# A change to a kernel

A Trainium2 kernel in raw Bass. Each change is traced through the code before it is run; then its result is given, and at the end why.

## The inputs

From the reference program:

~~~python
D_MODEL = 1024
BATCH = 1
SEQ = 256
DEPTH = 4
N_MIXERS = 3
N_MEM = 256
GRID_W = 64
HEAD_DIM = 64
ROPE_THETA = 10000.0
LN_EPS = 1e-5
RMS_EPS = 1e-6
MASK_VALUE = -1e30
FNET_GROUPS = 4
GQA_Q_HEADS = D_MODEL // HEAD_DIM
GQA_KV_HEADS = GQA_Q_HEADS // 4
Q_BLOCK = 128
DIL_PAIRS = ((128, 1), (512, 4), (2048, 16))
DIL_GROUPS = len(DIL_PAIRS)
DIL_HEADS = D_MODEL // HEAD_DIM
DIL_WIDTH = DIL_GROUPS * DIL_HEADS * HEAD_DIM
MEM_HEADS = 4
MEM_WIDTH = MEM_HEADS * HEAD_DIM
BRANCH_WIDTH = D_MODEL
INNER = BRANCH_WIDTH + MEM_WIDTH
TAIL = INNER + MEM_WIDTH
COLS_A = TAIL
COLS_B = GQA_Q_HEADS * HEAD_DIM + 2 * GQA_KV_HEADS * HEAD_DIM + TAIL
COLS_C = 3 * DIL_WIDTH + TAIL
N_LAYERS_A = (DEPTH + 2) // 3
N_LAYERS_B = (DEPTH + 1) // 3
N_LAYERS_C = DEPTH // 3
DEEPNORM_ALPHA = (2.0 * DEPTH) ** 0.25
DEEPNORM_BETA = (8.0 * DEPTH) ** -0.25
DEPTH_2 = 2
CHUNK = 128
D_MIX = D_MODEL
GMLP_HEADS = 4
GMLP_HEAD_DIM = 64
GMLP_W = GMLP_HEADS * GMLP_HEAD_DIM
SSD_HEADS = 6
def setup_inputs(seed=0):
    out = dict(first_inputs(seed))
    for name, value in second_inputs(seed + 1).items():
        if name != "x":
            out[name + "_2"] = value
    return out
def setup_inputs(seed=0):
    import zlib
    import numpy as np
    out = dict(_drawn_inputs(seed))
    spreads = {}
    factors = {'mem': 2.999,
     'w_mem_kv': 2.778,
     'q_norm_g': 8.0,
     'k_norm_g': 8.0,
     'gmlp_v_norm_g_2': 21.351,
     'gmlp_b_s_2': 8.0,
     'ssd_conv_b_2': 2.865,
     'ssd_norm_g_2': 4.023,
     'mla_q_norm_g_2': 8.0,
     'mla_kv_norm_g_2': 8.0,
     'final_norm_g_2': 22.465,
     'norm_mlp_g_2': 2.864}
    for name, (base, spread) in spreads.items():
        noise = np.random.default_rng([zlib.crc32(name.encode()), seed]).standard_normal(out[name].shape)
        drawn = base * np.exp(spread * noise) if base else spread * noise
        out[name] = __import__('jax').numpy.asarray(drawn.astype(out[name].dtype))
    for name, factor in factors.items():
        out[name] = (out[name] * factor).astype(out[name].dtype)
    return out
~~~

## The kernel

This version passes the check below. Parts that the changes do not touch are left out, as marked.

~~~python
from contextlib import ExitStack
import numpy as np
import concourse.bass as bass
from concourse import mybir
F32 = mybir.dt.float32
F32R = mybir.dt.float32r
I32 = mybir.dt.int32
ACT = mybir.ActivationFunctionType
ALU = mybir.AluOpType
AX = mybir.AxisListType
P = 128
S = 256
NB = S // P
D = 1024
# ... lines 15 to 47 left out
RAW_SLOTS = 3
SPLIT_SLOTS = 3
# ... lines 50 to 53 left out
CONST_AT = {}
def constants():
    t = token_order()
    parts = []
    def put(name, a):
# ... lines 59 to 61 left out
        CONST_AT[name] = (sum(x.shape[1] for x in parts), a.shape[1])
        parts.append(a)
    put("ident", np.eye(P))
# ... lines 65 to 80 left out
    put("axial_cos", np.concatenate([rc, cc], 1))
# ... lines 82 to 96 left out
    n_kept = sum(x.shape[1] for x in parts)
# ... lines 98 to 100 left out
    return np.ascontiguousarray(np.concatenate(parts, 1).astype(np.float32)), n_kept
def build(nc, A, out):
    _, n_kept = constants()
    with ExitStack() as ctx:
        def sb(name, shape, dt=F32):
            return ctx.enter_context(nc.sbuf_tensor(name, shape, dt))
        w_raw = sb("w_raw", [P, RAW_SLOTS, UNIT])
        w_hi = sb("w_hi", [P, SPLIT_SLOTS, UNIT], F32R)
        w_lo = sb("w_lo", [P, SPLIT_SLOTS, UNIT], F32R)
# ... lines 110 to 113 left out
        const = sb("const", [P, n_kept])
# ... lines 115 to 119 left out
        mkT = mem_kv[:, 0, :].rearrange("p (a m) -> p a m", a=2)
        mv = mem_kv[:, 1, :].rearrange("p (b n) -> p b n", b=NB)
        N_COL_A, N_COL_B = 80, 106
        col_a = sb("col_a", [P, N_COL_A])
# ... lines 124 to 132 left out
        bank = [ctx.enter_context(nc.psum_tensor(f"bank{i}", [P, 512], F32)) for i in range(8)]
        def K(name):
            at, n = CONST_AT[name]
            return const[:, at:at + n]
        ident = K("ident")
        class Steps:
            def __init__(self, name):
                self.sem = ctx.enter_context(nc.semaphore(name))
# ... lines 141 to 199 left out
        split_hi = Steps("split_hi")
        z_gated = Steps("z_gated")
        state_in = Steps("state_in")
        mixer_out = Steps("mixer_out")
        row_out = Steps("row_out")
        vector_step = Steps("vector_step")
# ... lines 206 to 211 stand in the diff
        rows_b_loaded = ctx.enter_context(nc.semaphore("rows_b_loaded"))
        ws_loaded = ctx.enter_context(nc.semaphore("ws_loaded"))
        gf_loaded = ctx.enter_context(nc.semaphore("gf_loaded"))
        stored = ctx.enter_context(nc.semaphore("stored"))
        units = []
        unit_done = {}
# ... lines 218 to 229 left out
        x_in = view(0, NB, D)
        mem_in = view(4096, NB, D)
        const_once = view(6144, 4 * HALF)
        rows_a = arena[0:N_COL_A, 7300:7300 + P]
# ... lines 234 to 264 left out
        tables_at = CONST_AT["dft_tok"][0]
        decay = const[:, tables_at:tables_at + NB * SSD_H * P].rearrange("p (i t) -> p i t", t=P)
# ... lines 267 to 270 left out
        assert CONST_AT["mla_cos"][0] >= tables_at + NB * SSD_H * P
# ... lines 272 to 284 left out
        def ln_cols(i):
            if i == 0:
                return col_a[:, 0:8], col_a[:, 8:16]
            return col_a[:, 16 + 8 * (i - 1):24 + 8 * (i - 1)], col_a[:, 48 + 8 * (i - 1):56 + 8 * (i - 1)]
# ... lines 289 to 302 left out
        block = ctx.enter_context(nc.Block())
# ... lines 304 to 309 left out
        C_EARLY_GATES = (4, 0, 1, "qm")
        C_PAIRS = [("d", 0, b) for b in range(NB)] + [("d", 1, b) for b in range(NB)] + [("d", 2, b) for b in range(NB)] + [("d", 3, b) for b in range(NB)]
# ... lines 312 to 352 left out
        def _(pe):
            def unit(source):
# ... lines 355 to 357 left out
                slot, (_, kts, n) = u % SPLIT_SLOTS, source
# ... lines 359 to 363 left out
            def hT(k, b=None):
                cols = slice(0, S) if b is None else slice(b * P, (b + 1) * P)
                return h_hi[:, k, cols], h_lo[:, k, cols]
            def rT(k, b=None):
                cols = slice(0, S) if b is None else slice(b * P, (b + 1) * P)
                return r_hi[:, k, cols], r_lo[:, k, cols]
# ... lines 370 to 381 left out
            def feature_major(key, b, source, act, reader=act_read, hidden=None, between=None):
# ... lines 383 to 387 left out
                _, kts, n = source
# ... lines 389 to 401 left out
            def token_major(keys, banks, sources, act, reader=act_read, hidden=None, opened=True, closed=True, between=None):
# ... lines 403 to 408 left out
                for s, source in enumerate(sources):
                    u, w = unit(source)
                    _, kts, n = source
# ... lines 412 to 428 left out
            def transposes(key, b, ins, reader, width=P):
# ... lines 430 to 433 left out
                for n, a in enumerate(ins):
                    i = nc.tensor.transpose(o[0:a.shape[1], n * width:n * width + P], a, ident)
                i.then_inc(product_done.sem, product_done.next(key))
            def hidden_from_rows(L, b0):
                for b in range(NB):
                    for j in range(4):
                        if b == 0:
                            pe.wait_ge(rows_normal.sem, rows_normal.at((L, 0, j // 2)))
                            if b0 + j in left:
                                pe.wait_ge(*left[b0 + j])
                            left[b0 + j] = tiles_read.after((L, "zt", j))
                        elif j < 2:
                            pe.wait_ge(rows_normal_v.sem, rows_normal_v.at(L))
                        else:
                            pe.wait_ge(rows_normal.sem, rows_normal.at((L, 1, 1)))
                        for m in range(2):
                            k = 2 * j + m
                            i = nc.tensor.transpose(bank[b0 + j][:, m * S + b * P:m * S + (b + 1) * P], z[:, b, k * P:(k + 1) * P], ident)
                        if b == NB - 1:
                            i.then_inc(product_done.sem, product_done.next((L, "zt", j)))
            def turn_rows(L, b, js=range(4)):
                for j in js:
# ... lines 456 to 462 left out
                    left[n_b] = (tiles_scaled if b == 0 and j != 1 else tiles_read).after((L, "zt", b, j))
                    for k in (2 * j, 2 * j + 1):
                        i = nc.tensor.transpose(bank[n_b][:, k % 2 * P:(k % 2 + 1) * P], z[:, b, k * P:(k + 1) * P], ident)
                    i.then_inc(product_done.sem, product_done.next((L, "zt", b, j)))
            def turn_last(L, b, js):
                for j in js:
# ... lines 469 to 472 left out
                    if b == 0:
                        if 4 + j in left:
                            pe.wait_ge(*left[4 + j])
                        left[4 + j] = (tiles_scaled if j % 2 else tiles_read).after((L, "zt", j))
                    for m in range(2):
                        k = 2 * j + m
                        i = nc.tensor.transpose(bank[4 + j][:, m * S + b * P:m * S + (b + 1) * P], z[:, b, k * P:(k + 1) * P], ident)
                    if b == 1:
                        i.then_inc(product_done.sem, product_done.next((L, "zt", j)))
            def turn_x(L, j):
                pe.wait_ge(*left[4 + j])
                left[4 + j] = act_read.after(("x", j))
                for b in range(NB):
                    for m in range(2):
                        i = nc.tensor.transpose(bank[4 + j][:, b * S + m * P:b * S + (m + 1) * P], tile_place(j)[:, m * S + b * P:m * S + (b + 1) * P], ident)
# ... lines 488 to 510 left out
            def stream_tiles(L, added, n):
                for j in (2 * n, 2 * n + 1):
                    if 4 + j in left:
                        pe.wait_ge(*left[4 + j])
                    left[4 + j] = tiles_read.after((L, "zt", j))
                    for b in range(NB):
                        pe.wait_ge(dve_read.sem, dve_read.at((*added, n, b)))
                        for m in range(2):
                            k = 2 * j + m
                            i = nc.tensor.transpose(bank[4 + j][:, m * S + b * P:m * S + (b + 1) * P], x[:, b, k * P:(k + 1) * P], ident)
                    i.then_inc(product_done.sem, product_done.next((L, "zt", j)))
# ... lines 522 to 534 left out
            def out_unit(L, i, n, k0, kts, bs=range(NB), turned=None):
                if bs[0] == 0:
                    open_unit[L, n, k0] = unit(rows_of(A["w_out"][i], k0 * P, kts, n * 512, 512))
                u, w = open_unit[L, n, k0]
                for b in bs:
                    for k in range(kts):
                        if n == 0 and b == 0 and k % 2 == 0:
                            pe.wait_ge(r_ready.sem, r_ready.at((L, (k0 + k) // 2)))
                        m = mm3(bank[2 * n + b][:, :], rT(k0 + k, b), [a[:, k, :] for a in w], False, k0 + k == 7)
                        if turned is not None and k == 1:
                            turned(L, 0, (0, 1))
                    if k0 == 4:
                        m.then_inc(product_done.sem, product_done.next((L, "wo", n, b)))
                    elif b == NB - 1:
# ... lines 549 to 554 stand in the diff
                           [mem_in[:, b, k * P:(k + 1) * P] for k in (2 * j, 2 * j + 1) for b in range(NB)], r_ready)
            pe.wait_ge(rows_a_loaded, 16 * ROW_A_DMAS)
# ... lines 557 to 566 stand in the diff
            left[5] = act_read.after(("mem", "v"))
            o = bank[5]
            for b in range(NB):
                for k in range(KT):
# ... lines 571 to 576 stand in the diff
                    pe.wait_ge(rows_b_loaded, 16 * ROW_B_DMAS)
                    if 2 in left:
                        pe.wait_ge(*left[2])
                    left[2] = act_read.after(("cols", "b"))
                    nc.tensor.transpose(bank[2][:, 0:N_COL_B], rows_b, ident[0:N_COL_B, 0:N_COL_B])\
                        .then_inc(product_done.sem, product_done.next(("cols", "b")))
                if kind == "a":
                    w = A["w_in_a"][j]
                    def spectrum():
                        if j == 0:
                            pe.wait_ge(consts_loaded, 32)
# ... lines 588 to 614 left out
                    def pair_scores(q):
                        if q == 0:
                            pe.wait_ge(act_read.sem, act_read.at((L, "qm")))
# ... lines 618 to 621 left out
                        for b in range(NB):
                            for par in range(2):
                                rows = slice(64 * par, 64 * par + 64)
                                i = nc.tensor.matmul(bank[4 + par][:, b * S:(b + 1) * S], qmT[rows, q, b * P:(b + 1) * P], mkT[rows, q, :], start=True, stop=True)
# ... lines 626 to 633 left out
                    def pair_values(q):
# ... lines 635 to 640 left out
                        for k in range(2):
                            for par in range(2):
                                i = nc.tensor.matmul(bank[B_OUT_BANK][64 * par:64 * par + 64, q * S:(q + 1) * S], mv[:, k, (2 * q + par) * DH:(2 * q + par + 1) * DH],
# ... lines 644 to 649 left out
                    feature_major((L, "qm"), A_QM_BANK[j], rows_of(w, 0, KT, INNER, MEM_W), hT, hidden=L if j == 0 else None)
# ... lines 651 to 677 left out
                elif kind == "b":
                    w = A["w_in_b"][0]
# ... lines 680 to 707 left out
                    def pair_scores(q):
                        kind, p = B_PAIRS[q]
                        if q == 0:
                            pe.wait_ge(act_read.sem, act_read.at((L, "qm")))
# ... lines 712 to 718 left out
                        for b in range(NB):
                            for par in range(2):
                                rows = slice(64 * par, 64 * par + 64)
                                qT_, kT_ = (b_qmT[rows, p, :], mkT[rows, p, :]) if kind == "m" else (bqT[rows, p, :], bkT[rows, p // 2, :])
# ... lines 723 to 799 left out
                else:
# ... lines 801 to 848 left out
                    def pair_scores(q):
                        kind, p, b = C_PAIRS[q]
                        if kind == "m":
                            if p == 0:
                                pe.wait_ge(gate_read.sem, gate_read.at((L, "qm")))
# ... lines 854 to 873 left out
                    def pair_turned(q):
                        for par in range(2):
                            pe.wait_ge(probs_scaled.sem, probs_scaled.at((L, q, par)))
                            pr = c_slot(q, par)
                            cols = [b * S + k * P for k in range(2) for b in range(NB)] if C_PAIRS[q][0] == "m" else [k * P for k in range(4)]
# ... lines 879 to 992 left out
            for l in range(2):
# ... lines 994 to 1161 left out
                def mix_out(n, kh, bs=range(NB)):
                    if bs[0] == 0:
                        open_unit[L, n, kh] = unit(rows_of(A["w_out_2"][l], kh * 512, 4, n * 512, 512))
# ... lines 1165 to 1239 left out
                def up(e):
                    for u in range(2):
                        feature_major((L, "up", e, u), (2 * e + u) % 4,
                                      rows_of(A["mlp_w1_2"][l], 0, KT, (2 * e + u) * 256, 256), hT,
                                      hidden=(L, "mlp") if e + u == 0 else None,
                                      between=(lambda: stream_tiles((L, "mlp"), (L, "wo"), 1)) if e + u == 0 else None)
                def down(e):
                    for u in range(2):
                        pe.wait_ge(r_ready.sem, r_ready.at((L, "up", e, u)))
                    for n in range(2):
                        token_major([(L, "dn", n, b) for b in range(NB)], [4 + 2 * n, 5 + 2 * n],
                                    [rows_of(A["mlp_w2_2"][l], e * 512, 4, n * 512, 512)],
# ... lines 1252 to 1260 left out
        def _(sp):
            def load_unit(u):
                source, kts, n = units[u]
                dst = w_raw[:, u % RAW_SLOTS, 0:kts * n].rearrange("p (k n) -> p k n", k=kts)
                if len(source.shape) == 3:
                    sp.dma_start(dst, source).then_inc(w_loaded[u % RAW_SLOTS], 16)
                else:
# ... lines 1268 to 1284 stand in the diff
                a = A[nm]
                flat = a.rearrange("l n -> (l n)") if len(a.shape) == 2 else a.rearrange("l k n -> (l k n)")
                n = flat.shape[0] // P
                sp.dma_start(rows_b[at:at + n, :], flat.rearrange("(k p) -> k p", p=P)).then_inc(rows_b_loaded, 16)
                at += n
            at = 0
            for nm in ("q_norm_g", "k_norm_g", "gmlp_v_norm_g_2", "ssd_dt_bias_2", "ssd_a_log_2", "ssd_d_2"):
                flat = A[nm].rearrange("l n -> (l n)")
                n = flat.shape[0]
                sp.dma_start(row[:, at:at + n], flat.partition_broadcast(P)).then_inc(rows_b_loaded, 16)
                at += n
# ... lines 1296 to 1301 stand in the diff
                        sp.dma_start(ws_raw, A["gmlp_w_s_2"][l].rearrange("h t s -> t h s")).then_inc(ws_loaded, 16)
            sp.wait_ge(product_done.sem, product_done.at(("d1", "co", 1)))
            sp.dma_start(gf, A["final_norm_g_2"].partition_broadcast(P)).then_inc(gf_loaded, 16)
            for b in range(NB):
                sp.wait_ge(row_out.sem, row_out.at(b))
                sp.dma_start(out[0, b * P:(b + 1) * P, :], z[:, b, :]).then_inc(stored, 16)
            sp.wait_ge(stored, 16 * NB)
        @block.gpsimd
        def _(pool):
            at = 0
            for a in (A["ln_in_g"], A["ln_in_b"], A["ln_g"], A["ln_b"]):
# ... lines 1313 to 1317 left out
        def _(act):
            def round_unit(u):
                _, kts, n = units[u]
                act.wait_ge(w_loaded[u % RAW_SLOTS], 16 * sum(len(units[n][0].shape) - 2 for n in range(u % RAW_SLOTS, u + 1, RAW_SLOTS)))
                if u >= SPLIT_SLOTS:
                    act.wait_ge(product_done.sem, product_done.at(unit_done[u - SPLIT_SLOTS]))
                nc.scalar.activation(w_hi[:, u % SPLIT_SLOTS, 0:kts * n], w_raw[:, u % RAW_SLOTS, 0:kts * n], ACT.Copy).then_inc(w_rounded.sem, w_rounded.next(u))
            def round_weights(key, ahead=SPLIT_SLOTS):
                for u in range(w_rounded.made, min(N_UNITS, product_done.unit[key] + 1 + ahead)):
                    round_unit(u)
            def evac(key, dst, src, func=ACT.Copy, scale=1.0, bias=0.0, ahead=SPLIT_SLOTS):
                round_weights(key, ahead)
                act.wait_ge(product_done.sem, product_done.at(key))
                args = {} if func == ACT.Copy else {"bias": bias}
                nc.scalar.activation(dst, src, func, scale=scale, **args).then_inc(act_read.sem, act_read.next(key))
            def flat2(a):
                return a.rearrange("p a b -> p (a b)")
            def hidden_hi(L, nxt, tiles, tiles_there):
                for j in range(4):
                    act.wait_ge(tiles_there.sem, tiles_there.at((L, "zt", j)))
                    nc.scalar.activation(flat2(h_hi[:, 2 * j:2 * j + 2, :]), tiles[:, j % 2, :], ACT.Copy)\
# ... lines 1339 to 1341 left out
            def half_hi(nxt, b, j, there):
                act.wait_ge(there.sem, there.made if there is tiles_scaled else there.at((L, "zt", b, j)))
# ... lines 1344 to 1348 left out
            def spectrum(L, j, g):
                round_weights((L, "f1", g, 0), 1)
# ... lines 1351 to 1354 left out
            def hidden_halves_hi(L, nxt, gain, shift):
                fourier = nxt[0] == "a"
                normal_rows(L, 0, 0)
                for j in (0, 2, 3):
# ... lines 1359 to 1361 left out
                    act.wait_ge(product_done.sem, product_done.at((L, "zt", 0, j)))
# ... lines 1363 to 1366 left out
                    ins.then_inc(tiles_scaled.sem, tiles_scaled.next((L, "zt", 0, j)))
                    half_hi(nxt, 0, j, tiles_scaled)
                    if j == 0:
                        half_hi(nxt, 0, 1, tiles_read)
                        round_weights((L, "zt", 1, 0), 1)
                if fourier:
                    normal_rows(L, 1, 0)
                    normal_rows(L, 1, 1)
                for j in range(4):
                    if fourier:
# ... lines 1377 to 1400 stand in the diff
                    evac(("cols", "b"), col_b[:], bank[2][:, 0:N_COL_B])
                if kind == "a":
                    def pair_exp(q):
                        round_weights((L, "s", q, 1), SPLIT_SLOTS - 1)
                        for par in range(2):
                            act.wait_ge(product_done.sem, product_done.at((L, "s", q, par)))
                            act.wait_ge(row_max.sem, row_max.at((L, q, par)))
# ... lines 1408 to 1412 left out
                    def pair_turned(q):
                        for par in range(2):
                            if q:
                                act.wait_ge(product_done.sem, product_done.at((L, "o", q - 1)))
                            evac((L, "t", q, par), probT[:, par, :], bank[B_TURN_BANK[par]][:, :], ahead=1)
                    def gate_silu(u):
                        round_weights((L, "gate", u), SPLIT_SLOTS - 1)
                        act.wait_ge(product_done.sem, product_done.at((L, "gate", u)))
                        nc.scalar.activation(flat2(gate[:, 2 * u:2 * u + 2, :]), bank[A_GATE_BANK[u]][:, :], ACT.Silu).then_inc(gate_read.sem, gate_read.next((L, "gate", u)))
                        round_weights((L, "gate", u))
                    evac((L, "qm"), flat2(qmT), bank[A_QM_BANK[j]][:, :], scale=0.125)
# ... lines 1424 to 1434 left out
                elif kind == "b":
                    def tokens(c):
                        for b in range(NB):
                            round_weights((L, "p", c, b), 1)
# ... lines 1439 to 1444 left out
                        round_weights((L, "p", c, 1))
                    def turn_q(t0):
                        for t in (t0, t0 + 1):
                            evac((L, "qt", t), flat2(bqT[:, 2 * t:2 * t + 2, :]), bank[B_TURN_BANK[t % 2]][:, :], scale=0.125, ahead=1)
                    def heads(q):
                        if 2 <= q < len(B_PAIRS) + 2:
                            for par in range(2):
                                round_weights((L, "t", q - 2, par), 0)
                                if q >= 3:
                                    act.wait_ge(product_done.sem, product_done.at(b_out_key(L, q - 3)))
                                evac((L, "t", q - 2, par), probT[:, par, :], bank[B_TURN_BANK[par]][:, :], ahead=0)
                        if q < len(B_PAIRS):
                            round_weights((L, "s", q, 1), SPLIT_SLOTS - 1)
# ... lines 1458 to 1468 left out
                    def gate_raw(u, b, func=ACT.Copy):
                        round_weights((L, "gate", u), 1)
                        act.wait_ge(product_done.sem, product_done.at((L, "gate", u)))
                        nc.scalar.activation(flat2(gate[:, 2 * u:2 * u + 2, :]), bank[b][:, :], func).then_inc(gate_read.sem, gate_read.next((L, "gate", u)))
                    def silu(u):
                        act.wait_ge(gate_read.sem, gate_read.at((L, "gate", u + 1)))
                        nc.scalar.activation(flat2(gate[:, 2 * u:2 * u + 4, :]), flat2(gate[:, 2 * u:2 * u + 4, :]), ACT.Silu).then_inc(gate_ready.sem, gate_ready.next((L, u)))
                    tokens(2)
                    tokens(0)
                    evac((L, "qm"), flat2(b_qmT), bank[1][:, :], scale=0.125, ahead=1)
                    heads(0)
                    for t in range(2):
                        evac((L, "kt", t), flat2(bkT[:, 2 * t:2 * t + 2, :]), bank[B_TURN_BANK[t]][:, :], ahead=1)
# ... lines 1482 to 1501 left out
                    round_weights((L, "t", 8, 1))
                    heads(11)
                else:
                    def pair_exp(q):
                        kind, _, _ = C_PAIRS[q]
                        round_weights((L, "s", q, 1), 0)
# ... lines 1508 to 1533 left out
                    def pair_turned(q):
                        round_weights((L, "t", q, 0), 0)
                        for par in range(2):
                            if q:
                                act.wait_ge(product_done.sem, product_done.at(c_out_key(L, q - 1)))
                            evac((L, "t", q, par), probT[:, par, :], bank[C_TURN_BANK[par]][:, :], ahead=0)
                    def turn(c, g):
                        for t in range(2):
                            evac((L, "xt", c, g, t), flat2((ckT if t else cqT)[:, g, 2 * (c % 2):2 * (c % 2) + 2, :]),
                                 bank[C_TURN_BANK[t]][:, :], scale=1.0 if t else 0.125, ahead=1)
                    def heads(*at, turned=None):
                        q = C_STEP.get(at)
                        if q is not None:
                            if q >= 1:
                                pair_turned(q - 1)
                            round_weights((L, "s", q, 1))
                            pair_exp(q)
                        if turned is not None:
                            if q is None:
                                round_weights((L, "xt", *turned, 0), SPLIT_SLOTS - 1)
                            turn(*turned)
                            round_weights((L, "xt", *turned, 1))
                        if q is not None:
                            pair_scaled(q)
                    def gate_raw(u, b):
                        round_weights((L, "gate", u), 1)
                        act.wait_ge(product_done.sem, product_done.at((L, "gate", u)))
                        nc.scalar.activation(flat2(gate[:, 2 * u:2 * u + 2, :]), bank[b][:, :], ACT.Copy)\
# ... lines 1562 to 1580 left out
                    for n, u in enumerate(C_EARLY_GATES):
                        heads("gates", n, turned=(1, 2) if n == 1 else None)
                        if u == "qm":
                            round_weights((L, "qm"), 1)
                            act.wait_ge(product_done.sem, product_done.at((L, "qm")))
                            nc.scalar.activation(flat2(c_qmT), bank[C_BANK["gates", n, 0]][:, :], ACT.Copy, scale=0.125).then_inc(gate_read.sem, gate_read.next((L, "qm")))
# ... lines 1587 to 1590 left out
                    nc.scalar.activation(flat2(gate[:, 8:10, :]), flat2(gate[:, 8:10, :]), ACT.Silu).then_inc(gate_ready.sem, gate_ready.next((L, "early")))
# ... lines 1592 to 1596 left out
                    nc.scalar.activation(flat2(gate[:, 4:6, :]), bank[2][:, :], ACT.Silu).then_inc(gate_read.sem, gate_read.next((L, "gate", 2)))
# ... lines 1598 to 1607 left out
                    nc.scalar.activation(flat2(gate[:, 6:8, :]), flat2(gate[:, 6:8, :]), ACT.Silu).then_inc(gate_ready.sem, gate_ready.next((L, "late")))
# ... lines 1609 to 1611 left out
                else:
# ... lines 1613 to 1616 left out
                    def tile_scaled(j):
                        act.wait_ge(product_done.sem, product_done.at((L, "zt", j)))
# ... lines 1619 to 1622 left out
                        ins.then_inc(tiles_scaled.sem, tiles_scaled.next((L, "zt", j)))
                    def tile_hi(j):
                        there = tiles_scaled if j % 2 else tiles_read
                        act.wait_ge(there.sem, there.at((L, "zt", j)))
# ... lines 1627 to 1640 left out
            def half_squares(L, key, b, n):
                cols = slice(n * 512, (n + 1) * 512)
                row_squares(z[:, b, cols], x[:, b, cols], S_(2 * b + n, 1), (L, key, b, n))
            for l in range(2):
# ... lines 1645 to 1665 left out
                def head_tiles(p):
                    evac((L, "qt", p), flat2(mqT[0:M_QK, 2 * p:2 * p + 2, :]), bank[QT_BANK[p]][0:M_QK, :], scale=float(M_QK) ** -0.5)
                    evac((L, "kt", p), flat2(mkvT[0:M_QK, 2 * p:2 * p + 2, :]), bank[KT_BANK[p]][0:M_QK, :])
# ... lines 1669 to 1680 left out
                def pair_turned(p):
                    for h in (2 * p, 2 * p + 1):
                        if p:
                            act.wait_ge(product_done.sem, product_done.at((L, "o", 0) if p == 1 else (L, "co", 0)))
                        evac((L, "t", h), probT[:, h % 2, 0:384], bank[MLA_TURN_BANK[h % 2]][:, 0:384], ahead=0)
# ... lines 1686 to 1705 left out
                evac((L, "rms"), masked[:, 0, 0:S], bank[RMS_BANK][:, 0:S])
                latents_hi(0)
                latents_hi(1)
                round_weights((L, "xbc", 1))
                latents_hi(2)
                for n in range(2):
                    for b in range(NB):
                        evac((L, "qb", n, b), qtok[:, b, n * 288:(n + 1) * 288], bank[QB_BANK[2 * n + b]][:, 0:288], ahead=2 + n * b)
                for n in range(2):
                    for b in range(NB):
                        key, o = (L, "kv", n, b), bank[KV_BANK[2 * n + b]][:, 0:384].rearrange("p (h d) -> p h d", h=3)
                        round_weights(key, 2 + n * b)
# ... lines 1718 to 1726 left out
                evac((L, "xs", 1), xs[:, 1, :], bank[XS_BANK[1]][:, 0:SSD_W], ahead=2)
# ... lines 1728 to 1735 left out
                evac((L, "st"), st_sb, bank[ST_BANK][:, 0:192])
                act.wait_ge(z_gated.sem, z_gated.at(L))
                for g in range(4):
                    row_squares(split_t[:, 1, 0:192], flat2(y_b)[:, 192 * g:192 * g + 192], S_(496 + g, 1), (L, "y", g))
# ... lines 1740 to 1755 left out
                nc.scalar.activation(flat2(r_hi[:, 0:2, :]), bank[GATING_BANK][:, :], ACT.Copy).then_inc(split_hi.sem, split_hi.next((L, "at")))
# ... lines 1757 to 1760 left out
                round_weights((L, "t", 3))
                act.wait_ge(product_done.sem, product_done.at((L, "co", 0)))
                nc.scalar.activation(flat2(r_hi[:, 5:7, :]), bank[HEAD_BANK[0]][:, :], ACT.Copy).then_inc(split_hi.sem, split_hi.next((L, "co", 0)))
# ... lines 1764 to 1766 left out
                round_weights((L, "co", 1))
                round_weights((L, "wo", 1, 0), SPLIT_SLOTS - 1)
                hidden_hi((L, "mlp"), (L, "mlp"), split_t, tiles_read)
                round_weights((L, "wo", 1, 1))
                for e in range(8):
# ... lines 1772 to 1775 left out
                    for u in range(2):
                        t = (2 * e + u) % 4
                        round_weights((L, "up", e, u))
# ... lines 1779 to 1787 left out
                        nc.scalar.activation(flat2(r_hi[:, t0:t0 + 2, :]), relu, ACT.Square).then_inc(square_hi.sem, square_hi.next((L, "up", e, u)))
            round_weights(("d1", "dn", 1, 1))
# ... lines 1790 to 1794 left out
        def _(dve):
            v = nc.vector
            def weights(key, ahead=SPLIT_SLOTS - 1):
                for u in range(w_split.made, min(N_UNITS, product_done.unit[key] + 1 + ahead)):
                    _, kts, n = units[u]
                    s, m = u % SPLIT_SLOTS, kts * n
                    dve.wait_ge(w_rounded.sem, w_rounded.at(u))
                    v.tensor_tensor(w_lo[:, s, 0:m], w_raw[:, u % RAW_SLOTS, 0:m], w_hi[:, s, 0:m].bitcast(F32), ALU.subtract)\
                        .then_inc(w_split.sem, w_split.next(u))
            def product(key, ahead=SPLIT_SLOTS - 1):
                weights(key, ahead)
                dve.wait_ge(product_done.sem, product_done.at(key))
# ... lines 1807 to 1821 left out
                    stt(t, a, -0.5, t, MUL, MUL)
                    stt(y, t, 1.5, y, ADD, MUL)
            def flat2(a):
                return a.rearrange("p a b -> p (a b)")
            def split(hi, lo, value):
                link(v.tensor_copy(hi, value))
                return v.tensor_tensor(lo, value, hi.bitcast(F32), SUB)
# ... lines 1829 to 1835 stand in the diff
                            k = 2 * j + m
                            src, dst = bank[b0 + j][:, m * S:(m + 1) * S], split_t[:, j % 2, m * S:(m + 1) * S]
                            if shift is None:
                                ins = v.tensor_scalar(dst, src, gain[:, k:k + 1], None, MUL)
                            else:
                                ins = v.tensor_scalar(dst, src, gain[:, k:k + 1], shift[:, k:k + 1], MUL, ADD)
                        ins.then_inc(tiles_read.sem, tiles_read.next((L, "zt", j)))
                    if j - 1 in js:
                        pair = slice(2 * j - 2, 2 * j)
                        dve.wait_ge(tiles_read.sem, tiles_read.at((L, "zt", j - 1)))
                        dve.wait_ge(h_rounded.sem, h_rounded.at((nxt, j - 1)))
                        v.tensor_tensor(flat2(h_lo[:, pair, :]), split_t[:, (j - 1) % 2, :], flat2(h_hi[:, pair, :]).bitcast(F32), SUB)\
# ... lines 1848 to 1851 left out
            def hidden_halves(L, nxt, gain, shift):
                def half_lo(b, j):
                    pair, cols = slice(2 * j, 2 * j + 2), slice(b * P, (b + 1) * P)
                    dve.wait_ge(h_rounded.sem, h_rounded.at((nxt, b, j)))
                    v.tensor_tensor(h_lo[:, pair, cols], tile_slot(j), h_hi[:, pair, cols].bitcast(F32), SUB).then_inc(h_ready.sem, h_ready.next((nxt, b, j)))
                def scaled(b, j):
                    product((L, "zt", b, j), 1)
# ... lines 1859 to 1861 left out
                    ins.then_inc(tiles_read.sem, tiles_read.next((L, "zt", b, j)))
                out_stats(L, 0, 0, SPLIT_SLOTS - 1)
# ... lines 1864 to 1875 left out
                weights((L, "zt", 1, 0), 1)
# ... lines 1877 to 1879 left out
                for j in range(5):
# ... lines 1881 to 1883 left out
                    if j:
                        dve.wait_ge(tiles_read.sem, tiles_read.at((L, "zt", 1, j - 1)))
# ... lines 1886 to 1900 left out
            def out_stats(L, n, b, ahead):
                product((L, "wo", n, b), ahead)
# ... lines 1903 to 1905 left out
            def gated(L, j, key, src, parts=range(3), ahead=SPLIT_SLOTS - 1):
                t, pair = split_t[:, 0, :], slice(2 * j, 2 * j + 2)
                for part in parts:
                    if part == 0:
                        product(key, ahead)
                        v.scalar_tensor_tensor(t, src, 1.0 / ALPHA, flat2(gate[:, pair, :]), MUL, MUL).then_inc(out_read.sem, out_read.next(key))
                    elif part == 1:
                        dve.wait_ge(out_read.sem, out_read.at(key))
                        v.tensor_copy(flat2(r_hi[:, pair, :]), t).then_inc(gated_hi.sem, gated_hi.next((L, j)))
                    else:
                        dve.wait_ge(gated_hi.sem, gated_hi.at((L, j)))
                        v.tensor_tensor(flat2(r_lo[:, pair, :]), t, flat2(r_hi[:, pair, :]).bitcast(F32), SUB).then_inc(r_ready.sem, r_ready.next((L, j)))
                        dve.wait_ge(r_ready.sem, r_ready.made)
            def normalise(i, parts):
                n = len(parts)
                link(v.reciprocal(S_(52 + 2 * (i % PROBS), n), S_(32 + 4 * (i % PROBS), n)))
                return S_(52 + 2 * (i % PROBS), n)
            for j in range(4):
                dve.wait_ge(split_hi.sem, split_hi.at(("mem", j)))
# ... lines 1925 to 1937 stand in the diff
            dve.wait_ge(consts_loaded, 32)
            dve.wait_ge(tables_rounded.sem, tables_rounded.at(0))
            v.tensor_tensor(flat2(dft_lo[:, :, :]), const_once, flat2(dft_hi[:, :, :]).bitcast(F32), SUB).then_inc(tables_split.sem, tables_split.next("lo"))
            for li, (kind, j) in enumerate(LAYERS):
                L = f"{kind}{j}"
                if kind == "a":
                    for g in range(4):
                        product((L, "f1", g, 1), SPLIT_SLOTS - 1 - j)
# ... lines 1946 to 1948 left out
                    if j == 1:
                        weights((L, "qm"), 1)
                    for q in range(2):
                        for par in range(2):
                            product((L, "s", q, par), 1)
# ... lines 1954 to 1962 left out
                            ins.then_inc(probs_normal.sem, probs_normal.next((L, q, par)))
                    weights((L, "gate", 0))
                    for of in (4, 0, 1, 2, 3):
                        key, n_b = ((L, "mo"), B_OUT_BANK) if of == 4 else ((L, "f2", of), A_SPECTRUM_BANK[of])
                        weights(key)
                        dve.wait_ge(gate_read.sem, gate_read.at((L, "gate", of)))
# ... lines 1969 to 1974 stand in the diff
                        gb = g.unsqueeze(1).to_broadcast([P, NB, DH])
                        tt(gcos[:, n, :, :], cos_t, gb, MUL)
                        g4 = g.rearrange("p (h r e) -> p h r e", h=2, r=2)
                        for b in range(NB):
                            s4 = sin_t[:, b, :].rearrange("p (h r e) -> p h r e", h=2, r=2)
                            o4 = gsin[:, n, b, :].rearrange("p (h r e) -> p h r e", h=2, r=2)
                            for r in range(2):
                                tt(o4[:, :, r, :], s4[:, :, r, :], g4[:, :, 1 - r, :], MUL)
                    def norms(at, n, key, src, before=None):
                        for b in range(NB):
                            weights((L, *key, b), 1)
# ... lines 1986 to 1988 left out
                        if before is not None:
                            weights((L, before), 1)
# ... lines 1991 to 2015 left out
                    def pair_max(q):
                        for par in range(2):
                            product((L, "s", q, par), 1)
# ... lines 2019 to 2029 left out
                    def heads_out(q):
# ... lines 2031 to 2034 left out
                        gated(L, q // 2 - 1 if q > 1 else 4, b_out_key(L, q), bank[B_OUT_BANK][:, :], ahead=0)
                    norms(0, 4, ("p", 2), k_sq[:, :, 0, :])
                    for b in range(NB):
                        weights((L, "p", 0, 0), b)
                        rope_k(b)
                    norms(8, 8, ("p", 0), b_sq, "qm")
                    rope_q(0, 0)
                    pair_max(0)
                    weights((L, "s", 0, 1))
# ... lines 2044 to 2046 left out
                    weights((L, "s", 1, 1))
                    pair_normal(1)
                    norms(24, 8, ("p", 1), b_sq)
                    weights((L, "gate", 4), 1)
                    rope_q(1, 0)
                    pair_max(2)
                    weights((L, "s", 2, 1))
                    rope_q(1, 1)
                    for q in range(3, len(B_PAIRS)):
                        pair_normal(q - 1)
                        pair_max(q)
                        weights((L, "s", q, 1))
# ... lines 2059 to 2062 left out
                    weights((L, "t", 8, 1), SPLIT_SLOTS)
                    heads_out(len(B_PAIRS) - 1)
                else:
# ... lines 2066 to 2068 left out
                    def rope(c, g, bs=range(NB)):
                        for b in bs:
                            product((L, "p", c, g, b))
                            if c + g:
                                product((L, "xt", *((c, g - 1) if g else (c - 1, 2)), 1))
# ... lines 2074 to 2094 left out
                    def pair_max(q):
                        kind, _, b = C_PAIRS[q]
                        for par in range(2):
                            sl = 2 * (q % 2) + par
                            product((L, "s", q, par), 1)
# ... lines 2100 to 2102 left out
                            else:
                                if q >= 2:
                                    product((L, "t", q - 2, par), 0)
# ... lines 2106 to 2116 left out
                    def heads_out(j, key):
                        weights(key, 0 if j == 3 else SPLIT_SLOTS - 1)
                        if j == 2:
                            dve.wait_ge(gate_read.sem, gate_read.at((L, "gate", 2)))
                        else:
                            dve.wait_ge(gate_ready.sem, gate_ready.at((L, "late" if j == 3 else "early")))
                        gated(L, j, key, bank[C_OUT_BANK][:, :], ahead=0 if j == 3 else SPLIT_SLOTS - 1)
                    def heads(*at):
                        if at in C_STEP:
# ... lines 2126 to 2128 left out
                            weights((L, "s", q, 1), SPLIT_SLOTS)
# ... lines 2130 to 2163 left out
                else:
# ... lines 2165 to 2174 left out
                    dve.wait_ge(act_read.sem, act_read.at(("cols", "b")))
                    gain, shift = ln_cols(li + 1)
                    for j in (0, 2):
# ... lines 2178 to 2182 left out
                        ins.then_inc(tiles_read.sem, tiles_read.next((L, "zt", j)))
# ... lines 2184 to 2203 left out
            for l in range(2):
# ... lines 2205 to 2343 left out
                def state_rows():
# ... lines 2345 to 2357 left out
                    v.tensor_tensor(yf, yf, flat2(zg), MUL).then_inc(z_gated.sem, z_gated.next(L))
# ... lines 2359 to 2472 left out
                def tile_scaled(j):
# ... lines 2474 to 2479 left out
                    ins.then_inc(tiles_read.sem, tiles_read.next(((L, "mlp"), "zt", j)))
                def tile_lo(j):
                    pair = slice(2 * j, 2 * j + 2)
                    dve.wait_ge(tiles_read.sem, tiles_read.at(((L, "mlp"), "zt", j)))
# ... lines 2484 to 2499 left out
                for e in range(8):
# ... lines 2501 to 2504 left out
                    for u in range(2):
# ... lines 2506 to 2510 left out
                        v.tensor_tensor(flat2(r_lo[:, t0:t0 + 2, :]), f, flat2(r_hi[:, t0:t0 + 2, :]).bitcast(F32), SUB).then_inc(r_ready.sem, r_ready.next((L, "up", e, u)))
# ... lines 2512 to 2538 left out
~~~

## The check

Each version is built for the chip and then run in the instruction-level simulator with its race detector on. The run must end, and the outputs must be finite and agree with the reference within bounds. A version can fail by a data race, a semaphore race, a deadlock, NaN or inf, wrong values, a read of memory that it has not written, or a refusal by the build. The simulator fills memory that was never written with NaN and refuses most reads of bytes that still belong to an earlier tile.

## Change 1, to the kernel above

~~~diff
--- before.py
+++ after.py
@@ -206,6 +206,7 @@
         w_loaded = [ctx.enter_context(nc.semaphore(f"w_loaded{i}")) for i in range(RAW_SLOTS)]
         ident_loaded = ctx.enter_context(nc.semaphore("ident_loaded"))
         consts_loaded = ctx.enter_context(nc.semaphore("consts_loaded"))
+        tables_loaded = ctx.enter_context(nc.semaphore("tables_loaded"))
         x_loaded = ctx.enter_context(nc.semaphore("x_loaded"))
         mem_loaded = ctx.enter_context(nc.semaphore("mem_loaded"))
         rows_a_loaded = ctx.enter_context(nc.semaphore("rows_a_loaded"))
@@ -549,6 +550,8 @@
                         m.then_inc(product_done.sem, product_done.next(("unit", u)))
                 unit_done[u] = (L, "wo", n, NB - 1) if k0 == 4 else ("unit", u)
             pe.wait_ge(ident_loaded, 16)
+            for _ in range(14):
+                nc.tensor.matmul(bank[3][:, 0:P], ident, ident, start=True, stop=True)
             pe.wait_ge(mem_loaded, 16)
             for j in range(4):
                 transposes(("mem", "t", j), 4 + j,
@@ -557,10 +560,11 @@
             left[0] = act_read.after(("cols", "a"))
             nc.tensor.transpose(bank[0][:, 0:N_COL_A], rows_a, ident[0:N_COL_A, 0:N_COL_A])\
                 .then_inc(product_done.sem, product_done.next(("cols", "a")))
+            for _ in range(6):
+                nc.tensor.matmul(bank[3][:, :], ident, mem_in[:, 0, 0:512], start=True, stop=True)
             for j in range(4):
                 pe.wait_ge(r_ready.sem, r_ready.at(("mem", "t", j)))
             feature_major(("mem", "k"), 4, rows_of(A["w_mem_kv"], 0, KT, 0, MEM_W), rT)
-            hidden_from_rows("in", 0)
             u, w = unit(rows_of(A["w_mem_kv"], 0, KT, MEM_W, MEM_W))
             if 5 in left:
                 pe.wait_ge(*left[5])
@@ -571,6 +575,7 @@
                     i = mm3(o[:, b * MEM_W:(b + 1) * MEM_W], rT(k, b), [a[:, k, :] for a in w], k == 0, k == KT - 1)
             i.then_inc(product_done.sem, product_done.next(("mem", "v")))
             unit_done[u] = ("mem", "v")
+            hidden_from_rows("in", 0)
             for li, (kind, j) in enumerate(LAYERS):
                 L = f"{kind}{j}"
                 if li == 1:
@@ -1268,17 +1273,17 @@
                     for part in range(2):
                         sp.dma_start(dst[:, :, part * n // 2:(part + 1) * n // 2], source[:, :, part, :]).then_inc(w_loaded[u % RAW_SLOTS], 16)
             sp.dma_start(const[:, 0:P], A["const"][:, 0:P]).then_inc(ident_loaded, 16)
+            sp.dma_start(mem_in, A["mem"][0].rearrange("(b p) d -> p b d", p=P)).then_inc(mem_loaded, 16)
             load_unit(0)
-            sp.dma_start(mem_in, A["mem"][0].rearrange("(b p) d -> p b d", p=P)).then_inc(mem_loaded, 16)
             xv = A["x"][0].rearrange("(c b a) d -> a b c d", a=4, b=4)
             for a in range(4):
-                for b in range(4):
-                    p0 = (a % 2) * 64 + b * 16
-                    sp.dma_start(x_in[p0:p0 + 16, a // 2, :], xv[a, b]).then_inc(x_loaded, 16)
+                p0 = (a % 2) * 64
+                sp.dma_start(x_in[p0:p0 + 64, a // 2, :], xv[a]).then_inc(x_loaded, 16)
             load_unit(1)
             load_unit(2)
             sp.dma_start(const_once, A["const"][:, n_kept:]).then_inc(consts_loaded, 16)
-            sp.dma_start(const[:, P:], A["const"][:, P:n_kept]).then_inc(consts_loaded, 16)
+            late = CONST_AT["axial_cos"][0]
+            sp.dma_start(const[:, P:late], A["const"][:, P:late]).then_inc(consts_loaded, 16)
             at = 0
             for nm in ("norm_mix_g_2", "norm_mlp_g_2", "ssd_conv_w_2", "ssd_conv_b_2", "mla_q_norm_g_2", "mla_kv_norm_g_2",
                        "ssd_norm_g_2", "gmlp_b_s_2"):
@@ -1296,6 +1301,8 @@
             for u in range(RAW_SLOTS, N_UNITS):
                 sp.wait_ge(w_split.sem, w_split.at(u - RAW_SLOTS))
                 load_unit(u)
+                if u == 2 * RAW_SLOTS:
+                    sp.dma_start(const[:, late:], A["const"][:, late:n_kept]).then_inc(tables_loaded, 16)
                 for l, key in enumerate((("c0", "wo", 1, 1), ("d0", "wst"))):
                     if u == product_done.unit[key] + RAW_SLOTS + 1:
                         sp.wait_ge(product_done.sem, product_done.at(key))
@@ -1377,24 +1384,27 @@
                         for g in ((0, 1), (2,), (3,), ())[j]:
                             spectrum(nxt, 1, g)
                     half_hi(nxt, 1, j, tiles_read)
-            round_unit(0)
             for j in range(4):
                 act.wait_ge(product_done.sem, product_done.at(("mem", "t", j)))
                 nc.scalar.activation(flat2(r_hi[:, 2 * j:2 * j + 2, :]), bank[4 + j][:, :], ACT.Copy).then_inc(split_hi.sem, split_hi.next(("mem", j)))
+            round_unit(0)
+            evac(("cols", "a"), col_a[:], bank[0][:, 0:N_COL_A], ahead=0)
             round_unit(1)
-            evac(("cols", "a"), col_a[:], bank[0][:, 0:N_COL_A])
-            act.wait_ge(x_loaded, 256)
+            act.wait_ge(x_loaded, 64)
             for b, n in BY_SCALAR:
+                if b == 1:
+                    round_unit(2)
                 act.wait_ge(row_stats.sem, row_stats.at(("in", b)))
                 nc.scalar.activation(z[:, b, n * 512:(n + 1) * 512], x_in[:, b, n * 512:(n + 1) * 512], ACT.Identity,
                                      scale=S_(8 + b, 1), bias=S_(10 + b, 1)).then_inc(rows_normal.sem, rows_normal.next(("in", b, n)))
+            evac(("mem", "k"), flat2(mkT[:, :, :]), bank[4][:, :], ahead=0)
+            evac(("mem", "v"), flat2(mv[:, :, :]), bank[5][:, :], ahead=0)
             hidden_hi("in", "a0", split_t, tiles_read)
             act.wait_ge(ident_loaded, 16)
             act.wait_ge(consts_loaded, 32)
             nc.scalar.activation(flat2(dft_hi[:, :, :]), const_once, ACT.Copy)
             nc.scalar.activation(ident_r[:], ident, ACT.Copy).then_inc(tables_rounded.sem, tables_rounded.next(0))
-            evac(("mem", "k"), flat2(mkT[:, :, :]), bank[4][:, :])
-            evac(("mem", "v"), flat2(mv[:, :, :]), bank[5][:, :])
+            round_weights(("a0", "qm"), 1)
             for li, (kind, j) in enumerate(LAYERS):
                 L = f"{kind}{j}"
                 if li == 1:
@@ -1829,7 +1839,7 @@
             def split_hidden(L, nxt, b0, gain, shift, js=range(4)):
                 for j in range(js[0], js[-1] + 2):
                     if j in js:
-                        product((L, "zt", j))
+                        product((L, "zt", j), 1 if L == "in" else SPLIT_SLOTS - 1)
                         if j >= 2:
                             dve.wait_ge(h_ready.sem, h_ready.at((nxt, j - 2)))
                         for m in range(2):
@@ -1925,13 +1935,15 @@
                 v.tensor_tensor(flat2(r_lo[:, 2 * j:2 * j + 2, :]), bank[4 + j][:, :], flat2(r_hi[:, 2 * j:2 * j + 2, :]).bitcast(F32), SUB)\
                     .then_inc(r_ready.sem, r_ready.next(("mem", "t", j)))
             weights(("mem", "k"), 0)
-            dve.wait_ge(x_loaded, 256)
+            dve.wait_ge(x_loaded, 64)
             for b in range(NB):
                 for n in range(2):
                     link(v.bn_stats(S_(128 + 12 * b + 6 * n, 6), x_in[:, b, n * 512:(n + 1) * 512]))
+                if b == 1:
+                    weights(("mem", "v"), 0)
                 row_norm("in", b)
             normal_half("in", x_in[:, 1, 0:512])
-            weights(("mem", "v"), 0)
+            weights(("a0", "qm"), 0)
             dve.wait_ge(act_read.sem, act_read.at(("cols", "a")))
             split_hidden("in", "a0", 0, *ln_cols(0))
             weights(("a0", "qm"))
@@ -1969,6 +1981,7 @@
                         gated(L, of, key, bank[n_b][:, :], ahead=1)
                 elif kind == "b":
                     dve.wait_ge(rows_b_loaded, 16 * ROW_B_DMAS)
+                    dve.wait_ge(tables_loaded, 16)
                     for n, g in enumerate((q_gain, k_gain)):
                         cos_t = K("axial_cos").rearrange("p (b d) -> p b d", b=NB)
                         sin_t = K("axial_sin").rearrange("p (b d) -> p b d", b=NB)
~~~

### Trace

1. The hunks in order.
 - New semaphore `tables_loaded`.
 - PE: 14 matmuls of `ident` into `bank[3][:, 0:P]`.
 - PE: six matmuls with `mem_in[:, 0, 0:512]` into `bank[3]`; `hidden_from_rows("in", 0)` leaves its place before the mem v unit.
 - PE: the same call put back after mem v.
 - SP: `mem_in` before unit 0, four x DMAs for sixteen, `const` cut at `late`.
 - SP: `const[:, late:]` sent at u = 6.
 - ACT: rounding of units 0, 1, 2 moved, `x_loaded` 64, mem k and mem v evacuated before `hidden_hi`, a new `round_weights(("a0", "qm"), 1)`.
 - DVE: ahead of 1 for "in" in `split_hidden`.
 - DVE: `x_loaded` 64, `weights` calls moved and added.
 - DVE: wait on `tables_loaded` in layer b.

2. Added matmuls. `pe.wait_ge(ident_loaded, 16)` stands before the 14, `pe.wait_ge(mem_loaded, 16)` before the six, so both operands are written. The operands are fp32 in SBUF. The outputs are 128 and 512 fp32 columns, the latter exactly one 2 KiB bank. Each has `start=True`, so nothing accumulates. Can another engine be in bank 3? The mem transposes use 4 to 7, cols a uses 0, mem k 4, mem v 5. Bank 3 is next written by the "zt" transposes for j = 3, also on PE, and DVE reads it only after that product. The Trainium skill's page on TensorE states that matmuls complete in program order, so the later increment covers the dummies.

3. Does a writer reuse `mem_in` while the six matmuls read it? They stand before the mem k unit in PE order. Any writer ordered behind mem k, mem v or "zt" products is behind them. The views over the arena at lines 234 to 264 are not printed; of the early writers, `r_hi`, `r_lo`, `col_a` and `mkT` are named apart from it, `z` is a view over it (`view(2048, NB, D)`) that ends where `mem_in` begins, and layer work follows "zt".

4. Unit numbers: mem k is 0, mem v 1, a0 qm 2. With `hidden_from_rows` after mem v, the unit index attached to ("in","zt",j) moves from 0 to 1. DVE's ahead goes from 2 to 1: 0+1+2 = 3 before, 1+1+1 = 3 now. `weights` reaches the same unit 2, already split by the new `weights(("a0", "qm"), 0)`.

5. Deadlock, start. ACT takes four `split_hi` copies, which wait only for the mem transposes. Then `round_unit(0)` waits for a DMA that SP sends unconditionally. DVE forms `r_lo`, then splits unit 0 after `w_rounded` 0. ACT's cols a waits for the PE transpose, which is in front of the `r_ready` waits. `round_unit(1)` needs only load 1. No circle so far.

6. Middle of the start. DVE waits 64, gives row_norm 0; ACT does (0,0) and (0,1). At b == 1 it rounds unit 2, which needs load 2 only, since 2 < SPLIT_SLOTS. Could `round_unit(2)` run twice? `hidden_from_rows` takes (1, j<2) from `rows_normal_v` and (1,1) from `rows_normal`, and DVE does `x_in[:, 1, 0:512]`, so `BY_SCALAR` has one entry with b = 1. DVE's `weights(("mem","v"), 0)` needs `w_rounded` 1, issued before that. Then row_norm 1 lets ACT finish (1,1).

7. The early evacuations on ACT. Mem k needs split 0 and `r_ready`; mem v needs split 1 and bank 5. Both PE units now precede "zt", so ACT's wait ahead of `hidden_hi` does not depend on its own later work. `ahead=0` asks for units up to 0 and 1, already rounded. The order of `act_read` stays cols a, mem k, mem v. "zt" then waits for `left[0]`, cols a, done.

8. Later units. `round_weights(("a0","qm"), 1)` reaches unit 3: raw slot 0 is reloaded after split 0, and the split slot is free after mem k. DVE's `weights(("a0","qm"))` wants units 3 and 4. ACT rounds 4 at the head of `evac((L,"qm"))`, needing mem v done and load 4 after split 1. Unit 5 waits for qm, which needs `h_ready` from `split_hidden`, issued before those weights. The circle does not close on printed lines.

9. The x load. `xv` is "(c b a) d -> a b c d" with a = b = 4, so c = 16. Old: `p0 = (a % 2) * 64 + b * 16` with rows c. New: 64 partitions, `xv[a]` read b-major then c: partition 16b + c, the same token 16c + 4b + a. Four DMAs times 16 make 64, matching both waits. The destination is [64, 1024], the source [4, 16, 1024], 65536 elements each. Does the builder accept unequal ranks? The destination is contiguous by partition, without a partition step in a later dimension; the source has strides 4D and 16D. The Trainium skill does not say how the shapes are compared, so this remains a risk without a printed line that refuses it.

10. The const cut. `consts_loaded` still gets two DMAs, 32, so its waits cover `const[:, P:late]` in full. Is anything past `late` read before `tables_loaded`? Layer a0 reads `ident` and the DFT tables. `decay` spans 2·6·128 = 1536 columns from `dft_tok` and the assert puts `mla_cos` behind them, which fits `dft_tok` followed by the rope tables; the order of the puts in 65 to 80 is left out. The axial tables are first read by DVE in layer b, right after the new wait.

11. Readers past `late` on other engines. Anything on PE or ACT in layers c and d comes behind products or rounds of DVE work that follows the b wait, so order is carried through. At u = 6 SP waits only for split 3, which precedes the b layer on DVE: no circle. `decay` is overwritten in layer d, long after this DMA's wait.

12. Weighing. The riskiest new access is the read of axial tables now loaded late, closed by `dve.wait_ge(tables_loaded, 16)`. The dummy matmuls are closed by PE order and the reordered start has no cycle. The remaining doubt is the unequal ranks of the x DMA, with equal element order. The forecast is a pass.

Verdict before the run: it passes the check (chance of passing: 77 in 100).

### Result

The version passed the check. It also gave the right result on a Trainium2 chip.

## Why change 1 passed

A near version deadlocked:

~~~text
DeadlockException: Deadlock detected!
simulate(): machine quiescent with 49 timeline(s) still parked — deadlock:
  core 0 I-11237: parked on SemWait { wait: SyncWait { sync_type: semaphore, id: 108, ant_name: Some("w_rounded"), wait_mode: sem_ge_imm, wait_value: Some(4), wait_reg: None }, receive_overhead_ns: 7 }
  core 0 I-14247: parked on SemWait { wait: SyncWait { sync_type: semaphore, id: 96, ant_name: Some("barrier_Pool_Activation_PE_DVE_SP_gather"), wait_mode: sem_ge_imm, wait_value: Some(4), wait_reg: None }, receive_overhead_ns: 8 }
[cut]
~~~

From that version to this one:

~~~diff
--- before.py
+++ after.py
@@ -1840,5 +1840,5 @@
                 for j in range(js[0], js[-1] + 2):
                     if j in js:
-                        product((L, "zt", j))
+                        product((L, "zt", j), 1 if L == "in" else SPLIT_SLOTS - 1)
                         if j >= 2:
                             dve.wait_ge(h_ready.sem, h_ready.at((nxt, j - 2)))
~~~

The riskiest place is DVE's `split_hidden("in", ...)`. `hidden_from_rows("in", 0)` now follows the mem v unit, so `("in", "zt", j)` carries unit 1 (unit 0 is mem k). `weights` runs to `product_done.unit[key] + 1 + ahead`. With `1 if L == "in" else SPLIT_SLOTS - 1` the bound is 1+1+1 = 3, so units 0 to 2 are covered. ACT rounds all three before `hidden_hi`, and DVE has already split unit 2 in `weights(("a0", "qm"), 0)`.

The near version has `product((L, "zt", j))`, with default 2: 1+1+2 = 4, so unit 3 is included. Its wait, `w_rounded.at(3)`, is value 4, which is the `w_rounded` wait the message prints for I-11237. The message does not name the engine; DVE in `weights` is likely, since the differing line raises exactly that demand. ACT rounds unit 3 only in `round_weights(("a0", "qm"), 1)`, behind `hidden_hi`, which waits for `tiles_read`, which DVE increments only after `product`. Each waits for the other; the parked barrier wait is likely a consequence.

The rule comes from the code: a lookahead may demand only units the other engine rounds before it needs this engine's result. The version also gave the right result on the chip.

The trace in hindsight. Step 4 decided it: it recounted the bound as "0+1+2 = 3 before, 1+1+1 = 3 now" and found unit 2 already split. It did not follow the default lookahead to unit 3, whose rounding stands behind `hidden_hi`; the near run shows that. Step 8 correctly has `round_weights(("a0", "qm"), 1)` reach unit 3.



The pass settles step 9's doubt: the build accepts the x DMA with unequal ranks. Steps 3, 6, 10 and 11 rested partly on left-out lines: the arena views, `BY_SCALAR`, the order of the constants and the later readers.

To carry over. When a product is moved past a weight unit, recount each lookahead keyed to it, and check that the other engine rounds the last unit demanded before it waits for this engine's next result.
